# A change to a kernel

A Trainium2 kernel in Tile. Each change is traced through the code before it is run; then its result is given, and at the end why.

## The inputs

From the reference program:

~~~python
D_MODEL = 1024
BATCH = 1
SEQ = 512
DEPTH = 1
CHUNK = 64
Q_BLOCK = 128
DA_HEADS = 4
DA_HEAD_DIM = 64
DA_WIDTH = DA_HEADS * 2 * DA_HEAD_DIM
SB_HEADS = 8
SB_HEAD_DIM = 64
SB_WIDTH = SB_HEADS * SB_HEAD_DIM
MIX_WIDTH = DA_WIDTH + SB_WIDTH
IN_WIDTH = 3 * DA_WIDTH + 3 * SB_WIDTH
REL_BUCKETS = 32
REL_MAX_DIST = 128
N_GROUPS = 4
EXPERTS_PER_GROUP = 8
N_EXPERTS = N_GROUPS * EXPERTS_PER_GROUP
TOP_K = 2
EXPERT_HIDDEN = 512
MOE_BLOCK = 256
EPS = 1e-6
kernel_name = "hymba_diff_stickbreak_hmoe_block"
_drawn_inputs = setup_inputs
def setup_inputs(seed: int = 0) -> dict:
    key = jax.random.key(seed)
    ks = jax.random.split(key, 24)
    f32 = jnp.float32
    nrm = lambda k, shape, s: jax.random.normal(k, shape, f32) * s
    gain = lambda k, shape: 1.0 + 0.02 * jax.random.normal(k, shape, f32)
    return {
        "x": jax.random.normal(ks[0], (BATCH, SEQ, D_MODEL), f32),
        "g_attn": gain(ks[1], (DEPTH, D_MODEL)),
        "w_in": nrm(ks[2], (DEPTH, D_MODEL, IN_WIDTH), D_MODEL ** -0.5),
        "qn_g": gain(ks[3], (DEPTH, DA_HEAD_DIM)),
        "kn_g": gain(ks[4], (DEPTH, DA_HEAD_DIM)),
        "lam_q1": nrm(ks[5], (DEPTH, DA_HEAD_DIM), 0.1),
        "lam_k1": nrm(ks[6], (DEPTH, DA_HEAD_DIM), 0.1),
        "lam_q2": nrm(ks[7], (DEPTH, DA_HEAD_DIM), 0.1),
        "lam_k2": nrm(ks[8], (DEPTH, DA_HEAD_DIM), 0.1),
        "subln_g": gain(ks[9], (DEPTH, 2 * DA_HEAD_DIM)),
        "sb_out_g": gain(ks[10], (DEPTH, SB_HEAD_DIM)),
        "rel_bias": nrm(ks[11], (REL_BUCKETS, DA_HEADS), 0.5),
        "w_o": nrm(ks[12], (DEPTH, MIX_WIDTH, D_MODEL), MIX_WIDTH ** -0.5),
        "g_ffn": gain(ks[13], (DEPTH, D_MODEL)),
        "w_router_g": nrm(ks[14], (DEPTH, D_MODEL, N_GROUPS), D_MODEL ** -0.5),
        "b_router_g": nrm(ks[15], (DEPTH, N_GROUPS), 0.01),
        "w_router_e": nrm(ks[16], (DEPTH, D_MODEL, N_EXPERTS), D_MODEL ** -0.5),
        "b_router_e": nrm(ks[17], (DEPTH, N_EXPERTS), 0.01),
        "w1": nrm(ks[18], (DEPTH, N_EXPERTS, D_MODEL, EXPERT_HIDDEN), D_MODEL ** -0.5),
        "w3": nrm(ks[19], (DEPTH, N_EXPERTS, D_MODEL, EXPERT_HIDDEN), D_MODEL ** -0.5),
        "w2": nrm(ks[20], (DEPTH, N_EXPERTS, EXPERT_HIDDEN, D_MODEL), EXPERT_HIDDEN ** -0.5),
    }
def setup_inputs(seed=0):
    import zlib
    import numpy as np
    out = dict(_drawn_inputs(seed))
    spreads = {}
    factors = {'qn_g': 2.784,
     'kn_g': 3.315,
     'lam_q1': 64.0,
     'subln_g': 10.544,
     'sb_out_g': 8.513,
     'b_router_g': 64.0,
     'b_router_e': 29.975,
     'g_ffn': 5.13}
    for name, (base, spread) in spreads.items():
        noise = np.random.default_rng([zlib.crc32(name.encode()), seed]).standard_normal(out[name].shape)
        drawn = base * np.exp(spread * noise) if base else spread * noise
        out[name] = __import__('jax').numpy.asarray(drawn.astype(out[name].dtype))
    for name, factor in factors.items():
        out[name] = (out[name] * factor).astype(out[name].dtype)
    return out
~~~

## The kernel

This version passes the check below. Parts that the changes do not touch are left out, as marked.

~~~python
from contextlib import ExitStack
from functools import partial
import numpy as np
import concourse.bass as bass
import concourse.tile as tile
from concourse import mybir
from concourse._compat import with_exitstack
F32 = mybir.dt.float32
F32R = mybir.dt.float32r
BF16 = mybir.dt.bfloat16
I32 = mybir.dt.int32
U32 = mybir.dt.uint32
# ... lines 13 to 17 left out
P = 128
SEQ = 512
D = 1024
NT = SEQ // P
# ... lines 22 to 27 left out
class Weave:
    def __init__(self):
        self.gens, self.due, self.tick = [], [], 0
    def add(self, gen):
        self.gens.append(gen)
    def later(self, n, fn):
        self.due.append((self.tick + n, fn))
# ... lines 35 to 39 left out
    def step(self):
# ... lines 41 to 43 left out
        for _, fn in now:
            fn()
        while self.gens:
            try:
                next(self.gens[0])
# ... lines 49 to 52 left out
    def fill(self, n):
        for _ in range(n):
            self.step()
    def flush(self):
        while self.due:
            now, self.due = sorted(self.due, key=lambda d: d[0]), []
            for _, fn in now:
                fn()
def run(*gens):
    gens = list(gens)
    while gens:
        for g in list(gens):
            try:
                next(g)
# ... lines 67 to 69 left out
def tile_block(ctx: ExitStack, tc: tile.TileContext, a: dict, out: bass.AP):
    nc = tc.nc
    const = ctx.enter_context(tc.tile_pool(name="const", bufs=1, side="left"))
    dram = ctx.enter_context(tc.tile_pool(name="dram", bufs=1, space=DRAM))
    psum = ctx.enter_context(tc.tile_pool(name="psum", bufs=2, space=PSUM))
    def bank(tag, shape=(P, 512), name=None):
        return psum.tile(list(shape), F32, tag=tag, name=name or f"ps_{tag}")
    pool_w8 = tc.alloc_tile_pool(name="w8", bufs=1, side="left", reuse_waits="tile")
    pool_q8 = tc.alloc_tile_pool(name="q8", bufs=1, side="left", reuse_waits="tile")
    pool_raw = tc.alloc_tile_pool(name="raw", bufs=1, side="left", reuse_waits="tile")
    pool_r = tc.alloc_tile_pool(name="rt", bufs=1, side="left", reuse_waits="tile")
    pool_at = tc.alloc_tile_pool(name="at", bufs=1, side="left", reuse_waits="tile")
    pool_mx = tc.alloc_tile_pool(name="mx", bufs=1, side="right", reuse_waits="tile")
    mix_a = pool_mx.tile([P, 2, 2, NT, 2, P], F32R, tag="ma", name="mix_a", bufs=1)
    mix_b = [pool_mx.tile([P, 2, NT, 2, P], F32R, tag="mb", name="mix_b", bufs=2) for _ in range(2)]
# ... lines 85 to 90 left out
    pool_ht = tc.alloc_tile_pool(name="ht", bufs=1, side="right", reuse_waits="tile")
# ... lines 92 to 99 left out
    for _ in range(2):
# ... lines 101 to 124 left out
    def split_pieces(i, eng):
        wh = pool_w8.tile([P, 2048], F32R, tag="w_h", name="w_h", bufs=2)
        wl = pool_w8.tile([P, 2048], F32R, tag="w_l", name="w_l", bufs=2)
        if i == N_IN + 4:
            wh, wl = (w.rearrange("p (k c) -> p k c", k=2) for w in (wh, wl))
            part = lambda w, n: w[:, :, 256 * n:256 * n + 256]
        else:
            wh, wl = (w.rearrange("p (k c) -> p k c", c=256) for w in (wh, wl))
            part = lambda w, n: w[:, 2 * n:2 * n + 2]
        split[i] = (wh, wl)
        def high(n):
            nc.scalar.copy(part(wh, n), raw[i, n])
        def low(n):
            eng.tensor_tensor(part(wl, n), raw[i, n], part(wh, n).bitcast(F32), op=ALU.subtract)
            load_w()
        return [lambda f=f, n=n: f(n) for j, _, n in PIECES if j == i for f in (high, low)]
# ... lines 141 to 154 left out
    for m in range(2):
        rows = slice(64 * m, 64 * m + 64)
        nc.sync.dma_start(gqk[rows, 0:1], col(a["qn_g"], 64))
        nc.sync.dma_start(gqk[rows, 1:2], col(a["kn_g"], 64))
    ident = const.tile([P, P], F32, name="ident")
    ones_f = const.tile([P, P], F32, name="ones_f")
    nc.vector.memset(ones_f, 1.0)
    nc.gpsimd.affine_select(ident, ones_f, pattern=[[1, P]], compare_op=ALU.is_equal, fill=0.0,
# ... lines 163 to 165 left out
    def keep_clock(n, tag="mm"):
        pb = bank(tag, (P, P))
        for _ in range(n):
# ... lines 169 to 175 left out
    sqs = [quad("kh", F32).rearrange("p a b c -> p a (b c)") for _ in range(2)]
# ... lines 177 to 187 left out
    def turn_x(t, *between):
        for h in range(2):
            pb = bank("tr")
            for k in range(4):
                c = (4 * h + k) * P
                nc.tensor.transpose(pb[:, k * P:(k + 1) * P], sqs[t][:, c:c + P], ident)
            ph = pb.rearrange("p (k t) -> p k t", k=4)
            dh = hTh[:, t, 4 * h:4 * h + 4]
            nc.scalar.copy(dh, ph)
            for f in between[h:h + 1]:
                f()
            nc.vector.tensor_tensor(hTl[:, t, 4 * h:4 * h + 4], ph, dh.bitcast(F32),
                                    op=ALU.subtract)
# ... lines 201 to 214 left out
    bt = pool_q8.tile([P, 4, 512], F32, tag="bt", name="bt")
# ... lines 216 to 225 left out
    def bias_rows():
        nc.vector.tensor_scalar(gsub, gsub, 0.8, None, op0=ALU.mult)
        for c0, c1 in ((0, 512), (512, 640)):
            pb = bank("o")
            nc.tensor.matmul(pb[:4, :c1 - c0], lhsT=rb, rhs=oh_rel[:, c0:c1], start=True, stop=True)
            nc.scalar.mul(vneg[:, c0:c1], pb[:4, :c1 - c0], -1.0)
        nc.sync.dma_start(vdram, vneg.unsqueeze(1).to_broadcast([4, P, 640]))
    def with_split(i, bundles, at=(5, 6, 7, 8, 9, 10, 11, 12)):
        todo = None
        for n, b in enumerate(bundles):
# ... lines 236 to 239 left out
            yield b
        for f in todo or []:
            f()
    def rows_bundles(lh, ll, w, t0, pb, order, first_k=True, last_k=True):
        wh, wl = w
        for u in range(2):
            for n, k in enumerate(order):
                st, sp = first_k and n + u == 0, last_k and n == len(order) - 1 and u == 1
                for x, y, first, last in ((ll, wh, st, False), (lh, wl, False, False), (lh, wh, False, sp)):
                    nc.tensor.matmul(pb[:, u], lhsT=x(t0 + u, k), rhs=y[:, k], start=first, stop=last,
                                     skip_group_check=True)
                if n % 2 == 1:
                    yield
    def cols_bundles(w, c, pb):
        wh, wl = w
        cs = slice(c * P, (c + 1) * P)
        for k in range(KC):
# ... lines 257 to 261 left out
            yield
    def halves(e):
        return slice(64 * e, 64 * e + 64), slice(64 - 64 * e, 128 - 64 * e)
    def put_q(qs, src, gain=None):
        g = [1.0 if gain is None else gain[halves(e)[0]] for e in range(2)]
        for e in range(2):
            hi, lo = halves(e)
            nc.scalar.activation(qs(hi, e), src(hi), AF.Copy, scale=g[e])
        def low():
            for e in range(2):
                hi, lo = halves(e)
                nc.vector.scalar_tensor_tensor(qs(lo, e), src(hi), g[e], qs(hi, e).bitcast(F32), op0=ALU.mult,
                                               op1=ALU.subtract)
        wv.chain((1, low))
    def put_k(kh, kl, src, gain=None):
        g = [1.0 if gain is None else gain[halves(e)[0]] for e in range(2)]
        for e in range(2):
            hi, lo = halves(e)
            nc.scalar.activation(kh(hi, e), src(hi), AF.Copy, scale=g[e])
        def low():
            for e in range(2):
                hi, lo = halves(e)
                nc.vector.scalar_tensor_tensor(kl(hi, e), src(hi), g[e], kh(hi, e).bitcast(F32), op0=ALU.mult,
                                               op1=ALU.subtract)
        def twin():
            for e in range(2):
                hi, lo = halves(e)
                nc.scalar.copy(kh(lo, e), kh(hi, e).bitcast(F32))
                nc.vector.tensor_copy(kl(lo, e), kl(hi, e).bitcast(F32))
        wv.chain((1, low), (1, twin))
    def make_v(i, res):
        v = pool_at.tile([P, NT, 256], F32, tag="v", name="v", bufs=2)
        res["v"] = v
        for t0 in (0, 2):
            pb = bank("mm", (P, 2, 256))
            yield from rows_bundles(lambda t, k: hTh[:, t, k], lambda t, k: hTl[:, t, k], split[i], t0, pb, range(KC))
            nc.scalar.copy(v[:, t0:t0 + 2], pb)
    def make_sb(i, n, res):
# ... lines 300 to 303 left out
        for c in range(2):
            pb = bank("mm")
            yield from cols_bundles(split[i], c, pb)
            src = lambda rows, pb=pb: pb[rows]
# ... lines 308 to 311 left out
            yield
    def make_da(i, n, res):
# ... lines 314 to 317 left out
        for t0 in (0, 2):
            pb = bank("mm", (P, 2, 256))
            yield from rows_bundles(lambda t, k: hTh[:, t, k], lambda t, k: hTl[:, t, k], split[i], t0, pb, range(KC))
# ... lines 321 to 323 left out
            rs = const.tile([P, 8], F32, tag="rs8", name="rs8", bufs=2)
            nc.scalar.activation(sq, flat, AF.Square)
            def total(ss=ss, sq=sq, rs=rs):
                nc.vector.reduce_sum(ss, sq, axis=AX.X)
                rstd_of(rs, ss, 64, 8)
            def norm(sq=sq, flat=flat, rs=rs):
                nc.vector.tensor_tensor(sq, flat, rs.unsqueeze(2).to_broadcast([P, 8, 64]), op=ALU.mult)
            def turn(t0=t0, sq=sq):
                sqf = sq.rearrange("p (u h g) d -> p u h (g d)", u=2, h=2)
                pt = bank("tr", (P, 2, 256))
                for h in range(2):
                    for u in range(2):
                        nc.tensor.transpose(pt[:, h, u * P:(u + 1) * P], sqf[:, u, h], ident)
                cs = slice(t0 * P, (t0 + 2) * P)
                src = lambda rows: pt[rows]
                if n == "q":
                    put_q(lambda r, e: res["q"][r, e, :, cs], src, gqk[:, 0:1])
                else:
                    put_k(lambda r, e: res["k"][0][r, e, :, cs], lambda r, e: res["k"][1][r, e, :, cs], src,
                          gqk[:, 1:2])
            wv.chain((1, total), (4, norm), (7, turn))
    def mix_out(*parts):
        for dh, dl, pb, gain in parts:
            nc.scalar.activation(dh, pb, AF.Copy, scale=gain)
        def low():
            for dh, dl, pb, gain in parts:
                nc.vector.scalar_tensor_tensor(dl, pb, gain, dh.bitcast(F32), op0=ALU.mult, op1=ALU.subtract)
        wv.chain((1, low))
    def scores(r, c, e, i):
# ... lines 353 to 355 left out
        pb = bank("sc")
# ... lines 357 to 359 left out
    def transposed(src, i, pool):
        n = (i + 1) * P
        pb = bank("tr")
        for j in range(i + 1):
            nc.tensor.transpose(pb[:, j * P:(j + 1) * P], src[:, j * P:(j + 1) * P], ident)
        dst = pool.tile([P, NT, P], F32, tag="pT", name="pT", bufs=3)
        nc.scalar.copy(dst[:, :i + 1], pb[:, :n].rearrange("p (j t) -> p j t", t=P))
        return dst
    def head_norm(o, src, sq, groups, width, after, gap=6):
        ss = const.tile([P, 8], F32, tag="ho", name="ho", bufs=2)[:, :groups]
        rs = const.tile([P, 8], F32, tag="hr", name="hr", bufs=2)[:, :groups]
        nc.scalar.activation(sq, src, AF.Square)
        def total():
            nc.vector.reduce_sum(ss, sq, axis=AX.X)
            rstd_of(rs, ss, width, groups)
        def norm():
            nc.vector.tensor_tensor(o, src, rs.unsqueeze(2).to_broadcast([P, groups, width]), op=ALU.mult)
        wv.chain((1, total), (4, norm), (gap, after))
    mixed = []
    def sb_tasks(pool, j, r):
        sigs, ats, pos = {}, {}, {}
        def weights(c, i, e):
            n = (i + 1) * P
            z = scores(r, c, e, i)
            sig, nsig = (pool.tile([P, SEQ + 1], F32, tag="p", name="p", bufs=8) for _ in range(2))
# ... lines 385 to 392 left out
            nc.vector.tensor_tensor_scan(rev, rev, ones_f[:, 0:1].to_broadcast([P, n + 1]), 1.0,
# ... lines 394 to 396 left out
        def values(c, i, e):
            if (i % 2, c, e) == (1, 0, 0):
                pos[i // 2] = bank("o", (P, 2, 2, 2, 64))
# ... lines 400 to 406 left out
            if (c, e) == (1, 1) and (single or i % 2 == 0):
                n = 1 if single else 2
                o = pool_at.tile([P, 8, 64], F32, tag="on", name="on", bufs=2)[:, :4 * n]
                def turn():
                    pb = bank("tr", (P, n, 2, P))
                    for u in range(n):
                        for cc in range(2):
                            nc.tensor.transpose(pb[:, u, cc], o[:, 4 * u + 2 * cc:4 * u + 2 * cc + 2]
                                                .rearrange("p e d -> p (e d)"), ident)
                    m = mixes[2 + j][:, :, i:i + n]
                    mix_out((m[:, 0], m[:, 1], pb, gsb))
                    mixed.append((j, i))
                po = pos[i // 2][:, i % 2:i % 2 + n]
                head_norm(o, po.rearrange("p u c e d -> p (u c e) d"), o, 4 * n, 64, turn, 6 if i else 3)
        def turn_w(c, i, e):
            ats[c, i, e] = transposed(sigs.pop((c, i, e)), i, pool)
        return [(weights, None, turn_w, values, (c, i, e)) for i in reversed(range(NT)) for c in range(2)
                for e in range(2)]
    neg_lam = const.tile([P, 1], F32, name="neg_lam")
    def make_lambda():
# ... lines 427 to 432 left out
        nc.vector.tensor_tensor(neg_lam, s2[:, 1:2], s2[:, 0:1], op=ALU.subtract)
        nc.vector.tensor_scalar(neg_lam, neg_lam, -0.2, None, op0=ALU.add)
    def da_tasks(pool, j, r):
        ps, ws, rcs, pos, outs = {}, {}, {}, {}, {}
        def weights(i, h):
# ... lines 438 to 443 left out
            for m in range(2):
# ... lines 445 to 451 left out
                p.append(e)
            ps[i, h] = (p, sm, rc, cf)
        def combine(i, h):
# ... lines 455 to 462 left out
        def values(i, h):
            if i % 2 == 0 and h == 0:
                pos[i // 2] = bank("o", (P, 2, 2, P))
                outs[i // 2] = pool_at.tile([P, 2, 2, P], F32, tag="on", name="on", bufs=2)
# ... lines 467 to 472 left out
            if i % 2 == 1 and h == 1:
                o4 = outs[i // 2].rearrange("p h u d -> p (h u) d")
                sq = pool.tile([P, SEQ + 1], F32, tag="p", name="p", bufs=8)[:, :SEQ].rearrange("p (g d) -> p g d", g=4)
                def turn():
                    pb = bank("tr", (P, 2, 2, P))
                    for hh in range(2):
                        for u in range(2):
                            nc.tensor.transpose(pb[:, hh, u], o4[:, 2 * hh + u], ident)
                    m = mixes[j][:, :, i - 1:i + 1]
                    mix_out(*((m[:, 0, :, hh], m[:, 1, :, hh], pb[:, hh], gsub) for hh in range(2)))
                head_norm(o4, o4, sq, 4, P, turn, 8)
        return [(weights, combine, turn_w, values, (i, h)) for i in range(NT) for h in range(2)]
# ... lines 485 to 505 left out
    w1 = a["w1"][0].rearrange("e (h p r) f -> e h p (r f)", h=2, p=P)
    w3 = a["w3"][0].rearrange("e (h p r) f -> e h p (r f)", h=2, p=P)
# ... lines 508 to 511 left out
    slots, ring, both = [("xs", "e0", 1), ("xs", "e1", 1), ("q8", "bt", 1)], [0], []
# ... lines 513 to 516 left out
    slots.append(("mx", "mb", 2))
    def ring_tile():
        pool, tag, bufs = slots[ring[0] % len(slots)]
        ring[0] += 1
        if tag == "ma":
            if ring[0] > len(slots):
                return ring_tile()
            if not both:
                both.append(pools[pool].tile([P, 2, 2048], F32, tag=tag, name=tag, bufs=bufs))
# ... lines 526 to 528 left out
    def hidden_order(p):
        a, b = range(2), ("w1", "w3")
        return [(n, h) for h in a for n in b] if p == 0 else [(n, h) for n in b for h in a]
    def load_parts(p):
        last = p == NP - 1
        t = {}
        for n, h in hidden_order(p) + [("w2", 0), ("w2", 1)]:
            src = {"w1": w1, "w3": w3, "w2": w2c if last else w2}[n]
            cuts = 2 if last and n + str(h) in ("w31", "w20", "w21") else 1
            for c in range(cuts):
                for e in range(2):
                    if c == 0:
                        t[n, h, e] = ring_tile()
                    dst, part = t[n, h, e], src[2 * p + e, h]
# ... lines 543 to 546 left out
                    if n == "w2":
                        nc.sync.dma_start(dst[:, :, cs], part[:, :, cs])
                    else:
                        nc.sync.dma_start(dst[:, cs], part[:, cs])
                    if c == cuts - 1:
                        yield t
        yield t
    loads = load_parts(0)
    x_tile = []
    def open_x():
        pool_ht.release()
        pools["xs"] = tc.alloc_tile_pool(name="xs", bufs=1, side="right", reuse_waits="tile")
# ... lines 559 to 561 left out
        x_tile.append(xs)
        next(loads), next(loads)
        pools["xs"].seal()
    def add_x(t0, nt, c0, pb):
        w = 512 // nt
        acc = x_tile[0][:, t0:t0 + nt, c0:c0 + w]
        nc.vector.tensor_tensor(acc, pb, acc, op=ALU.add)
    def out_first(c):
        if c == 0:
            open_x()
        for ks in (range(4), range(4, KF)) if c == 0 else (range(KF),):
            for t0 in (0, 2):
                pb = bank("mm", (P, 2, 256))
                yield from rows_bundles(mix_high, mix_low, split[N_IN + c], t0, pb, ks)
# ... lines 576 to 580 left out
    before, ones_b = tmp([P, P], "before", BF16), tmp([P, P], "ones_b", BF16)
    iota_s = const.tile([P, SLOTS], F32, name="iota_s")
    def router_loads():
# ... lines 584 to 595 left out
        nc.gpsimd.affine_select(before, ones_f, pattern=[[1, P]], compare_op=ALU.is_gt, fill=0.0,
                                base=0, channel_multiplier=-1)
        nc.gpsimd.memset(ones_b, 1.0)
        def gains():
            for n, c0, w in (("w_router_g", 0, 4), ("w_router_e", 4, 32)):
                nc.vector.tensor_tensor(wr[:, :, c0:c0 + w], parts[n].rearrange("p h (r c) -> p (h r) c", r=4),
                                        gfp.rearrange("p h r -> p (h r)").unsqueeze(2).to_broadcast([P, KC, w]),
# ... lines 603 to 608 left out
    def half_turn(t, h):
        xh = x_tile[0][:, t, h * 512:(h + 1) * 512]
        pb = bank("tr")
        xp = xh.rearrange("p (b r) -> p r b", r=4)
        for r in range(4):
            nc.tensor.transpose(pb[:, r * P:(r + 1) * P], xp[:, r], ident)
        x2T[2 * t + h] = pool_raw.tile([P, 4, P], F32, tag="w_raw", name="x2T", bufs=4)
        nc.scalar.copy(x2T[2 * t + h], pb.rearrange("p (k t) -> p k t", k=4))
    def squares(t):
        for h in range(2):
            sq2 = pool_at.tile([P, 512], F32, tag="qn", name="sq2", bufs=2)
            nc.scalar.activation(sq2, x_tile[0][:, t, h * 512:(h + 1) * 512], AF.Square, accum_out=ssq[:, t, h:h + 1])
    def norm_after(n, t):
        for _ in range(n):
            yield
# ... lines 624 to 628 left out
    def logits(t):
        pl = bank("sc", (P, 36))
        for k in range(KC):
# ... lines 632 to 634 left out
            if k == 3:
                yield
        nc.vector.scalar_tensor_tensor(lg[:, t], pl, rstd2[:, t:t + 1], rbias, op0=ALU.mult, op1=ALU.add)
        yield
    def out_last(t):
        wh, wl = split[N_IN + 4]
        for h in range(2):
            pb = bank("mm")
            for k in range(2):
# ... lines 644 to 648 left out
                yield
# ... lines 650 to 656 left out
    def route(t):
        s = slice(t, t + 1)
        nc.vector.reduce_max(gm[:, s], lg[:, t, 0:4], axis=AX.X)
        yield
        nc.vector.scalar_tensor_tensor(eq[:, t], lg[:, t, 0:4], gm[:, s], desc, op0=ALU.is_ge, op1=ALU.mult)
        yield
        nc.vector.reduce_max(gi[:, s], eq[:, t], axis=AX.X)
        yield
        nc.vector.tensor_scalar(pen[:, t], eq[:, t], gi[:, s], -1.0, op0=ALU.is_equal, op1=ALU.add)
        yield
        nc.vector.scalar_tensor_tensor(le[:, t].rearrange("p (g e) -> p g e", g=4),
                                       pen[:, t].unsqueeze(2).to_broadcast([P, 4, 8]), BIG, lge[:, t],
                                       op0=ALU.mult, op1=ALU.add)
        yield
        nc.vector.max(m8[:, t], le[:, t])
        yield
        nc.vector.max_index(i8[:, t], m8[:, t], le[:, t])
        yield
        nc.vector.tensor_copy(idx[:, t], i8[:, t, 0:2])
        yield
        nc.vector.tensor_scalar(a1[:, t], iota_e, idx[:, t, 0:1], None, op0=ALU.is_equal)
        yield
# ... lines 679 to 686 left out
    def match(oh, rk, ts_):
        n = ts_.stop - ts_.start
        nc.vector.tensor_tensor(oh[:, ts_], rk[:, ts_].unsqueeze(3).to_broadcast([P, n, 2, SLOTS]),
                                iota_s.unsqueeze(1).unsqueeze(1).to_broadcast([P, n, 2, SLOTS]), op=ALU.is_equal)
    def gather_part(px, oh, h, ts_):
        for t in ts_:
            x2 = x_tile[0][:, t, h * 512:(h + 1) * 512].rearrange("p (b r) -> p r b", r=4)
            one = oh[:, t].rearrange("p e s -> p (e s)").bitcast(F32)
            for r in range(4):
                nc.tensor.matmul(px[h][:, r], lhsT=x2[:, r], rhs=one, start=(t == NT - 1 and r == 0),
                                 stop=(t == 0 and r == 3), skip_group_check=True)
    def turn_x2(t):
        half_turn(t, 0)
        yield
        half_turn(t, 1)
        yield
    def router_first():
        for _ in range(3):
            next(loads)
        yield from out_last(3)
        squares(3)
        yield from out_last(2)
        norm_done(3)
        squares(2)
        last = out_last(1)
        for t in (3, 2):
            half_turn(t, 0)
            yield
            next(last)
            yield
            half_turn(t, 1)
            yield
            next(last)
            yield
        for _ in last:
            yield
        norm_done(2)
        squares(1)
    for c in range(4):
        wv.add(with_split(N_IN + c, out_first(c), at=(2, 3, 4, 5, 6, 7, 8, 9)))
    wv.add(router_first())
    pool_w = tc.alloc_tile_pool(name="pw", bufs=1, side="left", reuse_waits="tile")
    small_loads()
    wv.fill(2)
    turn_x(1)
    nc.gpsimd.tensor_scalar(gqk[:, 0:1], gqk[:, 0:1], -0.125, None, op0=ALU.mult)
    scale(2)
    square(3)
    wv.fill(4)
    turn_x(2)
    scale(3)
    wv.fill(4)
    turn_x(3)
    wv.fill(8)
    bias_rows()
    wv.fill(8)
    nc.sync.dma_start(bt, bass.AP(tensor=vdram.tensor, offset=vdram.offset + 127,
                                    ap=[[639, P], [640 * P, 4], [1, 512]]))
    wv.fill(20)
    nc.vector.memset(bt[0:64, :, 448:512], BIG)
    make_lambda()
    wv.fill(2)
    tasks = (da_tasks(pool_w, 0, res["da", 0]) + da_tasks(pool_w, 1, res["da", 1])
             + sb_tasks(pool_w, 0, res["sb", 0]) + sb_tasks(pool_w, 1, res["sb", 1]))
    fills = [6] * 16 + [2] * 15 + [3] + [4] * 4 + [3] * 12 + [4] * 4
    also = {n: [lambda: next(loads)] for n in (40, 42, 44, 46, 48, 49, 50)}
    also[34] = [router_loads]
    attention(tasks, lambda n: fills[n], lambda n: 3, lambda n: [f() for f in also.get(n, ())])
    while (1, 0) not in mixed:
        wv.step()
    wv.fill(3)
    xs = x_tile[0]
    while wv.step():
        pass
    run(out_last(0))
    norm_done(1)
    run(logits(3))
    run(turn_x2(1))
    squares(0)
    run(logits(2))
    run(route(3), route(2), norm_after(2, 0))
    run(turn_x2(0))
    pool_w.release()
    pool_at.release()
    pools["n"] = tc.alloc_tile_pool(name="experts", bufs=1, side="right", reuse_waits="tile")
# ... lines 772 to 778 stand in the diff
    run(logits(1))
    run(logits(0))
    count(3), count(2)
    def half_match(n, t):
        for _ in range(n):
            yield
        place(t)
        match(oh0, rank[:, :, 0:2], slice(t, t + 2))
    keep_clock(12)
    run(route(1), route(0), half_match(0, 2))
    px = [bank("tr", (P, 4, P)) for _ in range(2)]
    gather_part(px, oh0, 0, (3, 2))
    count(1), count(0)
    gather_part(px, oh0, 1, (3, 2))
    ahead = load_parts(1)
# ... lines 794 to 803 stand in the diff
    nc.vector.tensor_tensor(ge, lg[:, :, 0:4], gm.unsqueeze(2).to_broadcast([P, NT, 4]), op=ALU.subtract)
    nc.vector.tensor_tensor(e2[:, :, 0], m8[:, :, 1], m8[:, :, 0], op=ALU.subtract)
    nc.scalar.activation(ge, ge, AF.Exp)
    nc.scalar.activation(e2[:, :, 0], e2[:, :, 0], AF.Exp)
    nc.vector.tensor_tensor(a2, act, a1, op=ALU.subtract)
    nc.vector.reduce_sum(gs, ge, axis=AX.X)
    nc.vector.scalar_tensor_tensor(den, e2[:, :, 0], 1.0, gs, op0=ALU.add, op1=ALU.mult)
    nc.vector.reciprocal(den, den)
    nc.vector.tensor_tensor(e2[:, :, 1], e2[:, :, 0], den, op=ALU.mult)
    nc.vector.tensor_tensor(a1, a1, den.unsqueeze(2).to_broadcast([P, NT, NE]), op=ALU.mult)
    nc.vector.tensor_tensor(a2, a2, e2[:, :, 1:2].to_broadcast([P, NT, NE]), op=ALU.mult)
    nc.vector.tensor_tensor(gate, a1, a2, op=ALU.add)
    gate_hl = small([P, NT, NE, 2], "gate_hl", F32R)
    nc.vector.tensor_copy(gate_hl[:, :, :, 0], gate)
    nc.vector.tensor_tensor(gate_hl[:, :, :, 1], gate, gate_hl[:, :, :, 0].bitcast(F32), op=ALU.subtract)
    for s in range(NT):
        nc.tensor.matmul(pr[:, NT], lhsT=ones_b, rhs=act[:, s], start=(s == 0), stop=(s == NT - 1))
    cmax = tmp([P, 1], "cmax")
    nc.vector.reduce_max(cmax, pr[:, NT], axis=AX.X)
    cint = small([P, 1], "cint", I32)
    nc.vector.tensor_scalar(cint, cmax, -1.0, None, op0=ALU.add)
    nc.vector.tensor_scalar(cint, cint, 6, None, op0=ALU.arith_shift_right)
    pool_r.release()
    pool_raw.release()
    work = tc.alloc_tile_pool(name="work", bufs=1, side="left", reuse_waits="tile")
    def wk(tag, shape, dt=F32, bufs=1):
        return work.tile(list(shape), dt, tag=tag, name=tag, bufs=bufs)
    def one_hot(rk):
        oh = pools["n"].tile([P, NT, 2, SLOTS], F32R, tag="oh", name="oh", bufs=1)
        match(oh, rk, slice(0, NT))
        return oh
    def dispatch(oh, gt, px=None):
        ohs = [oh[:, t].rearrange("p e s -> p (e s)") for t in range(NT)]
        d = {"px": px}
        def gather(h, ts_=tuple(reversed(range(NT)))):
# ... lines 839 to 901 stand in the diff
                for f in next(between, ()):
                    f()
            if (n, h) == ("w1", 1):
                sl = swish(ph, d)
        return gated(sl, ph, d)
    def swish(ph, d):
        sl = wk("sl", [P, HID], bufs=1)
        nc.scalar.activation(sl, ph["w1"], AF.Silu, scale=d["rsl"])
        return sl
    def gated(sl, ph, d):
        for c in (slice(0, 256), slice(256, 512)):
            nc.vector.scalar_tensor_tensor(sl[:, c], ph["w3"][:, c], d["rsl"], sl[:, c], op0=ALU.mult, op1=ALU.mult)
        return sl
    def turn_hidden(sl):
        pb = bank("o", (P, 4, P))
# ... lines 917 to 924 stand in the diff
        nc.vector.scalar_tensor_tensor(yl, py, gsl, yh.bitcast(F32), op0=ALU.mult, op1=ALU.subtract)
    def new_y():
        return wk("yh", [P, 2, 512], F32R), wk("yl", [P, 2, 512], F32R)
    def output_product(py, ht, j, c, e, w):
        nc.tensor.matmul(py[c][64 * e:64 * e + 64], lhsT=ht[:, j, 64 * e:64 * e + 64], rhs=w,
                         start=(j == 0), stop=(j == 3))
    def outputs(t, ht, gsl, between):
        between = iter(between)
        py = [bank("sc") for _ in range(2)]
        for h in range(2):
            for jj in range(2):
                for c in range(2):
                    for e in range(2):
                        output_product(py, ht, 2 * h + jj, c, e,
                                       t["w2", h, e][:, jj * D + c * 512:jj * D + c * 512 + 512])
                    for f in next(between, ()):
                        f()
        return put_both(py, gsl)
    def put_both(py, gsl):
        yh, yl = new_y()
        for c in range(2):
            put_y(yh[:, c], yl[:, c], py[c], gsl)
        return yh, yl
    sums = []
    def combine(y, oht, c, ts_=range(NT), first=False):
        yh, yl = y
        if not sums:
            sums.append(pool_mx.tile([P, NT, D], F32, tag="ma", name="sums", bufs=1))
        cs = slice(c * 512, (c + 1) * 512)
        for t in ts_:
            pc = bank("o")
            nc.tensor.matmul(pc, lhsT=oht[:, t], rhs=yl[:, c], start=True, stop=False)
            nc.tensor.matmul(pc, lhsT=oht[:, t], rhs=yh[:, c], start=False, stop=True)
            nc.vector.tensor_tensor(sums[0][:, t, cs], pc, (xs if first else sums[0])[:, t, cs], op=ALU.add)
    def overflow():
        turn = [0]
        def half_slot(src):
            turn[0] += 1
            w = wk("yh" if turn[0] % 2 else "yl", [P, 1024])
            nc.gpsimd.dma_start(w, src)
            return w
        with tc.If(rounds > 0):
            with tc.For_i(0, rounds, 1):
                nc.vector.tensor_scalar(rank, rank, -float(SLOTS), None, op0=ALU.add)
                with tc.For_i(0, NP, 1) as iv:
                    rk, gt = wk("ork", [P, NT, 2]), wk("ogt", [P, NT, 2, 2])
                    nc.vector.tensor_copy(rk, rank[:, :, bass.ds(iv * 2, 2)])
                    nc.vector.tensor_copy(gt, gate_hl[:, :, bass.ds(iv * 2, 2)].bitcast(F32))
                    dd = dispatch(one_hot(rk), gt.rearrange("p t e h -> p t (e h)"))
                    dd["finish"]()
                    for h in range(2):
                        dd["gather"](h)
                        dd["take"](h)
                    ph = {n: bank("mm") for n in ("w1", "w3")}
                    for n, h in hidden_order(1):
                        for e in range(2):
                            src = (w1 if n == "w1" else w3)[bass.ds(iv * 2 + e, 1), h].rearrange("o p f -> p (o f)")
                            for r in range(0, 4, 2):
                                w = half_slot(src[:, r * HID:(r + 2) * HID])
                                for u in range(2):
                                    hidden_product(ph, dd, n, h, r + u, e, w[:, u * HID:(u + 1) * HID])
                    ht = turn_hidden(gated(swish(ph, dd), ph, dd))
                    py = [bank("sc") for _ in range(2)]
                    for h in range(2):
                        for e in range(2):
                            src = w2[bass.ds(iv * 2 + e, 1), h].rearrange("o p j d -> p (o j) d")
                            for jj in range(2):
                                w = half_slot(src[:, jj])
                                for c in range(2):
                                    output_product(py, ht, 2 * h + jj, c, e, w[:, c * 512:c * 512 + 512])
                    y = put_both(py, dd["gsl"])
                    for c in range(2):
                        combine(y, dd["oht"], c)
    def pair_dispatch(p, oh=None, px=None):
        if oh is None:
            oh = one_hot(rank[:, :, 2 * p:2 * p + 2])
        return dispatch(oh, gate_hl[:, :, 2 * p:2 * p + 2].bitcast(F32).rearrange("p t e h -> p t (e h)"), px)
    d = pair_dispatch(0, oh0, px)
    d["gather"](0, (1, 0))
# ... lines 1004 to 1015 stand in the diff
            rounds = nc.values_load(cint[0:1, 0:1], min_val=0, max_val=7)
        if not last:
            for nxt in ahead if p == 0 else load_parts(p + 1):
                pass
        early = not last and p != pause
        during, after = [[] for _ in range(16)], [[] for _ in range(8)]
        if p == 0:
            def first_gather(d=d):
                d["gather"](1, (1, 0))
# ... lines 1025 to 1053 stand in the diff
                combine(*prev, c)
            prev = None
            overflow()
            begin(p + 1)
            nd = following[p + 1]
            nd["finish"]()
            for h in range(2):
                nd["gather"](h)
                nd["take"](h)
        tiles, d = nxt, following[p + 1]
    keep_clock(3, "sc")
    yh, yl = new_y()
    TAIL = ("p0", "p1", "s0", "p2", "s1", "p3", "s2", "s3")
    pieces = [(c, c + 256) for c in range(0, D, 256)]
    def last_product(c0, c1):
        h, n = c0 // 512, c1 - c0
        cs = slice(c0 % 512, c0 % 512 + n)
        py = bank("sc")[:, :n]
        for j in range(4):
            for e in range(2):
                w = tiles["w2", h, e].rearrange("p (j d) -> p j d", j=4)
                nc.tensor.matmul(py[64 * e:64 * e + 64], lhsT=ht[:, j, 64 * e:64 * e + 64], rhs=w[:, j, cs],
                                 start=(j == 0), stop=(j == 3))
        put_y(yh[:, h, cs], yl[:, h, cs], py, d["gsl"])
    def last_sum(c0, c1):
        stores = (1, 3) if c0 >= 512 else (3,)
        h, n = c0 // 512, c1 - c0
        cs = slice(c0 % 512, c0 % 512 + n)
        tags = ("tr", "tr", "sc", "o") if c1 == D else ("mm", "o", "mm", "o")
        pcs = [bank(tag)[:, :n] for tag in tags]
        for t in range(NT):
            nc.tensor.matmul(pcs[t], lhsT=d["oht"][:, t], rhs=yh[:, h, cs], start=True, stop=False)
        for t in range(NT):
            nc.tensor.matmul(pcs[t], lhsT=d["oht"][:, t], rhs=yl[:, h, cs], start=False, stop=True)
            acc = sums[0][:, t, c0:c1]
            nc.vector.tensor_tensor(acc, pcs[t], acc, op=ALU.add)
            if t in stores:
                first = max([0] + [s + 1 for s in stores if s < t])
                nc.sync.dma_start(out[0, first * P:(t + 1) * P, c0:c1].rearrange("(t p) d -> p t d", p=P),
                                  sums[0][:, first:t + 1, c0:c1])
    for f, i in TAIL:
        (last_product if f == "p" else last_sum)(*pieces[int(i)])
    pools["n"].release()
    pools["xs"].release()
    pool_mx.release()
    work.release()
    pool_q8.release()
    pool_w8.release()
_STARTS = [(-511, 15), (-90, 14), (-63, 13), (-45, 12), (-31, 11), (-22, 10), (-15, 9), (-11, 8),
           (-7, 7), (-6, 6), (-5, 5), (-4, 4), (-3, 3), (-2, 2), (-1, 1), (0, 0),
           (1, 17), (2, 18), (3, 19), (4, 20), (5, 21), (6, 22), (7, 23), (8, 24), (12, 25), (16, 26),
           (23, 27), (32, 28), (46, 29), (64, 30), (91, 31)]
def rel_onehot():
    rel = np.arange(-511, 129)
    oh = np.zeros((32, 640), np.float32)
    for i, (s, b) in enumerate(_STARTS):
        e = _STARTS[i + 1][0] if i + 1 < len(_STARTS) else 129
        oh[b, (rel >= s) & (rel < e)] = 1.0
    return oh
_INS = ['x', 'g_attn', 'w_in', 'qn_g', 'kn_g', 'lam_q1', 'lam_k1', 'lam_q2', 'lam_k2', 'subln_g',
        'sb_out_g', 'rel_bias', 'w_o', 'g_ffn', 'w_router_g', 'b_router_g', 'w_router_e', 'b_router_e',
        'w1', 'w3', 'w2']
def kernel(**inputs):
    import concourse.bacc as bacc
    from concourse.bass_utils import run_bass_kernel_spmd
    nc = bacc.Bacc("TRN2", target_bir_lowering=False, num_devices=1)
    arrays, aps = {}, {}
    data = {n: np.ascontiguousarray(inputs[n]) for n in _INS}
    data["rel_onehot"] = rel_onehot()
    for n, v in data.items():
        arrays[f"in_{n}"] = v
        aps[n] = nc.dram_tensor(f"in_{n}", v.shape, mybir.dt.from_np(v.dtype), kind="ExternalInput").ap()
    out = nc.dram_tensor("out", (1, SEQ, D), F32, kind="ExternalOutput").ap()
    with tile.TileContext(nc) as tc:
        tile_block(tc, aps, out)
    r = run_bass_kernel_spmd(nc, [arrays], core_ids=[0])
    return r.results[0]["out"]
~~~

## The check

Each version is built for the chip and then run in the instruction-level simulator with its race detector on. The run must end, and the outputs must be finite and agree with the reference within bounds. A version can fail by a data race, a semaphore race, a deadlock, NaN or inf, wrong values, a read of memory that it has not written, or a refusal by the build. The simulator fills memory that was never written with NaN and refuses most reads of bytes that still belong to an earlier tile. Tile gives a tile its slot at its first write; tiles of one tag take their slots in the order in which the code first writes them, while other ready work may be reordered; a deadlock over slots is found when the kernel is built.

## Change 1, to the kernel above

~~~diff
--- before.py
+++ after.py
@@ -772,7 +772,8 @@
     for tiles in loads:
         pass
     small = lambda shape, name, dt=F32: pools["n"].tile(list(shape), dt, name=name)
-    turner = small([P, NT, P + 6], "turner", F32R)
+    ident_r = small([P, P], "ident_r", F32R)
+    scales = small([P, NT, 6], "scales", F32R)
     pr = bank("o", (P, NT + 1, NE))
     rank = small([P, NT, NE], "rank")
     oh0 = pools["n"].tile([P, NT, 2, SLOTS], F32R, tag="oh", name="oh", bufs=1)
@@ -794,10 +795,10 @@
     for _ in range(8):
         next(ahead)
     run(half_match(0, 0))
-    nc.gpsimd.tensor_copy(turner[:, :, :P], ident.unsqueeze(1).to_broadcast([P, NT, P]))
+    nc.gpsimd.tensor_copy(ident_r, ident)
     rs = rstd2.unsqueeze(2)
-    nc.gpsimd.tensor_copy(turner[:, :, P + 4:P + 5], rs)
-    nc.gpsimd.tensor_tensor(turner[:, :, P + 5:], rs, turner[:, :, P + 4:P + 5].bitcast(F32), op=ALU.subtract)
+    nc.gpsimd.tensor_copy(scales[:, :, 4:5], rs)
+    nc.gpsimd.tensor_tensor(scales[:, :, 5:], rs, scales[:, :, 4:5].bitcast(F32), op=ALU.subtract)
     ge = tmp([P, NT, 4], "ge")
     gs, e2, den = tmp([P, NT], "gs"), tmp([P, NT, 2], "e2"), tmp([P, NT], "den")
     gate, a2 = tmp([P, NT, NE], "gate"), tmp([P, NT, NE], "a2")
@@ -839,63 +840,69 @@
             if not d["px"]:
                 d["px"] = [bank("tr", (P, 4, P)) for _ in range(2)]
             gather_part(d["px"], oh, h, ts_)
-        def gather_halves():
-            d["px"] = []
-            for h in range(2):
-                pb = bank("sc")
-                for t in reversed(range(NT)):
-                    for q in range(2):
-                        part = wk("part", [P, 2, 256], F32R, bufs=2)
-                        whole = x_tile[0][:, t, h * 512:(h + 1) * 512].rearrange("p (b r) -> p r b", r=4)
-                        whole = whole[:, 2 * q:2 * q + 2]
-                        hi, lo = (part[:, m].rearrange("p (r b) -> p r b", r=2) for m in range(2))
-                        nc.scalar.copy(hi, whole)
-                        nc.vector.tensor_tensor(lo, whole, hi.bitcast(F32), op=ALU.subtract)
-                        yield
-                        for m in (1, 0):
-                            nc.tensor.matmul(pb[:, q * 256:q * 256 + 256], lhsT=ohs[t], rhs=part[:, m],
-                                             start=(t == NT - 1 and q == 0 and m == 1),
-                                             stop=(t == 0 and q == 1 and m == 0), skip_group_check=True)
-                st = wk("part", [P, 512], bufs=2)
-                nc.scalar.copy(st, pb)
-                yield
-                px = bank("tr", (P, 4, P))
-                for r in range(4):
-                    nc.tensor.transpose(px[:, r], st[:, r * P:(r + 1) * P], ident)
-                d["px"].append(px)
+        def prepare(n):
+            h, t, q = n // 8, NT - 1 - n // 2 % NT, n % 2
+            part = d[n] = wk("part", [P, 2, 256], F32R, bufs=2)
+            whole = x_tile[0][:, t, h * 512:(h + 1) * 512].rearrange("p (b r) -> p r b", r=4)[:, 2 * q:2 * q + 2]
+            hi, lo = (part[:, m].rearrange("p (r b) -> p r b", r=2) for m in range(2))
+            nc.scalar.copy(hi, whole)
+            nc.vector.tensor_tensor(lo, whole, hi.bitcast(F32), op=ALU.subtract)
+        def quarter(n, tag="sc"):
+            h, t, q = n // 8, NT - 1 - n // 2 % NT, n % 2
+            if n % 8 == 0:
+                d["rows"] = bank(tag)
+            for m in (1, 0):
+                nc.tensor.matmul(d["rows"][:, q * 256:q * 256 + 256], lhsT=ohs[t], rhs=d[n][:, m],
+                                 start=(n % 8 == 0 and m == 1), stop=(n % 8 == 7 and m == 0), skip_group_check=True)
+            if n + 2 < 16:
+                prepare(n + 2)
+            if n % 8 == 7:
+                d["st"] = wk("st", [P, 512])
+                nc.scalar.copy(d["st"], d["rows"])
+        def turn():
+            d["px"] = d["px"] or []
+            px = bank("tr", (P, 4, P))
+            for r in range(4):
+                nc.tensor.transpose(px[:, r], d["st"][:, r * P:(r + 1) * P], ident)
+            d["px"].append(px)
         def take(h):
             if h == 0:
                 d["xt"] = wk("xt", [P, KC, P])
             for r in (0, 2):
                 nc.vector.tensor_tensor(d["xt"][:, 4 * h + r:4 * h + r + 2], d["px"][h][:, r:r + 2],
                                         gfp[:, h, r:r + 2].unsqueeze(2).to_broadcast([P, 2, P]), op=ALU.mult)
-        def finish():
+        def finish(tag="mm"):
             oht = wk("oht", [P, NT, P], F32R, bufs=2)
             gsl = pools["n"].tile([P, 1], F32, tag="gsl", name="gsl", bufs=2)
             rsl = pools["n"].tile([P, 1], F32, tag="rsl", name="rsl", bufs=2)
             g4 = pools["n"].tile([P, NT, 6], F32, tag="g4", name="g4", bufs=2)
-            nc.scalar.copy(turner[:, :, P:P + 4], gt)
             for u in range(2):
-                pb = bank("tr", (P, 2, 256))
+                pb = bank(tag)
+                pt = pb[:, :2 * P].rearrange("p (t s) -> p t s", t=2)
+                pg = pb[:, 2 * P:2 * P + 12].rearrange("p (t s) -> p t s", t=2)
                 for t in range(2):
-                    nc.tensor.matmul(pb[:, t, :P + 6], lhsT=ohs[2 * u + t], rhs=turner[:, 2 * u + t], start=True,
-                                     stop=True)
-                nc.scalar.copy(oht[:, 2 * u:2 * u + 2], pb[:, :, :P])
-                nc.vector.tensor_copy(g4[:, 2 * u:2 * u + 2], pb[:, :, P:P + 6])
+                    nc.tensor.matmul(pt[:, t], lhsT=ohs[2 * u + t], rhs=ident_r, start=True, stop=True)
+                    nc.tensor.matmul(pg[:, t], lhsT=ohs[2 * u + t], rhs=scales[:, 2 * u + t], start=True, stop=True)
+                nc.scalar.copy(oht[:, 2 * u:2 * u + 2], pt)
+                nc.vector.tensor_copy(g4[:, 2 * u:2 * u + 2], pg)
             for e in range(2):
                 rows = slice(64 * e, 64 * e + 64)
                 nc.vector.reduce_sum(gsl[rows], g4[rows, :, 2 * e:2 * e + 2], axis=AX.XY)
             nc.vector.reduce_sum(rsl, g4[:, :, 4:6], axis=AX.XY)
             d["oht"], d["gsl"], d["rsl"] = oht, gsl, rsl
-        d["gather"], d["halves"], d["take"], d["finish"] = gather, gather_halves(), take, finish
+        nc.scalar.copy(scales[:, :, 0:4], gt)
+        for f in (gather, prepare, quarter, turn, take, finish):
+            d[f.__name__] = f
         return d
     def hidden_product(ph, d, n, h, r, e, w):
         nc.tensor.matmul(ph[n][64 * e:64 * e + 64], lhsT=d["xt"][:, 4 * h + r, 64 * e:64 * e + 64], rhs=w,
                          start=(h == 0 and r == 0), stop=(h == 1 and r == 3))
     def hidden(p, t, d, between):
-        ph = {n: bank("mm") for n in ("w1", "w3")}
+        ph = {}
         between = iter(between)
         for n, h in hidden_order(p):
+            if n not in ph:
+                ph[n] = bank("mm")
             for r in range(4):
                 for e in range(2):
                     hidden_product(ph, d, n, h, r, e, t[n, h, e][:, r * HID:(r + 1) * HID])
@@ -917,8 +924,8 @@
         ht = sl.rearrange("p (j t) -> p j t", j=4)
         for j in range(4):
             nc.tensor.transpose(pb[:, j], sl[:, j * P:(j + 1) * P], ident)
-            if j % 2:
-                nc.scalar.copy(ht[:, j - 1:j + 1], pb[:, j - 1:j + 1])
+        for j in (0, 2):
+            nc.scalar.copy(ht[:, j:j + 2], pb[:, j:j + 2])
         return ht
     def put_y(yh, yl, py, gsl):
         nc.scalar.activation(yh, py, AF.Copy, scale=gsl)
@@ -1004,12 +1011,10 @@
     d["take"](0)
     prev, following, pause = None, {}, 10
     def begin(p):
-        following[p] = pair_dispatch(p)
-    def gather_on(p, n=1):
-        for _ in range(n):
-            next(following[p]["halves"], None)
-    def finish(p):
-        following[p]["finish"]()
+        d = following[p] = pair_dispatch(p)
+        d["prepare"](0), d["prepare"](1)
+    def call(p, name, *args):
+        following[p][name](*args)
     for p in range(NP):
         last = p == NP - 1
         if p == 1:
@@ -1025,29 +1030,35 @@
                 d["take"](1)
             during[1] = [first_gather]
             during[6] = [d["finish"], partial(begin, 1)]
-            for n in range(6 + 1, 16):
-                during[n].append(partial(gather_on, 1, 2))
-        else:
-            if prev:
-                for n in range(8):
-                    during[4 + n].append(partial(combine, *prev, n // 4, (n % 4,), p == 1))
-            if early:
-                if p + 1 not in following:
+        elif prev:
+            for n in range(8):
+                during[3 + n].append(partial(combine, *prev, n // 4, (n % 4,), p == 1))
+        rest = []
+        if early:
+            if p + 1 in following:
+                work_on = [(n - 4, "quarter", n) for n in range(4, 16)] + [(5, "turn"), (16, "turn")]
+            else:
+                if p:
                     begin(p + 1)
-                for n in range(16):
-                    during[n].append(partial(gather_on, p + 1, 2 if n > 8 and n % 2 else 1))
+                n0 = 6 + 1 if p == 0 else 0
+                work_on = [(n0 + n * (15 - n0) // 16, "quarter", n) for n in range(16)]
+                work_on += [(2 + n0 + (15 - n0) // 2, "turn"), (16, "turn")]
+            for n, *what in work_on:
+                (during[n] if n < 16 else rest).append(partial(call, p + 1, *what))
         sl = hidden(p, tiles, d, during)
-        if early:
-            gather_on(p + 1, 100)
+        for f in rest:
+            f()
         ht = turn_hidden(sl)
         if last:
             break
         if early:
             nd = following[p + 1]
             nd["take"](0), nd["take"](1)
-            after[1] = [partial(finish, p + 1)]
+            nd["finish"]()
             if p + 2 < NP and p + 1 != pause:
-                after[1 + 1] = [partial(begin, p + 2)]
+                after[0].append(partial(begin, p + 2))
+                for n in range(4):
+                    after[4 + n].append(partial(call, p + 2, "quarter", n, "mm"))
         prev = outputs(tiles, ht, d["gsl"], after), d["oht"]
         if p == pause:
             for c in range(2):
~~~

### Trace

**1. Hunks in order.**
- Hunk 1: `turner` [P,NT,134] becomes `ident_r` [P,P] and `scales` [P,NT,6], both F32R and single-buffered.
- Hunk 2: GpSimd fills `ident_r` and columns 4 and 5 of `scales`.
- Hunk 3:
  - `gather_halves` is split into `prepare`, `quarter` and `turn`, with tags `part` (2), `st` (new, 1), `sc` or `mm`, and `tr`.
  - `finish(tag="mm")` takes its bank from `mm` instead of `tr`, and splits one product into two.
  - The copy of `gt` moves from `finish` into `dispatch`.
  - `hidden` takes its `mm` banks lazily.
- Hunk 4: the `turn_hidden` copies come after all four transposes.
- Hunk 5: `begin` also prepares quarters 0 and 1; `call` is new.
- Hunk 6: a new placement table `work_on`; `finish` moves ahead of `outputs`; quarters 0..3 run inside `outputs` on `mm`.

**2. `ident_r` and `scales`: who writes them first?**
`nc.gpsimd.tensor_copy(ident_r, ident)` and the copies into columns 4:5 and 5: stand before `pair_dispatch(0, oh0, px)`. Columns 0:4 come from `nc.scalar.copy(scales[:, :, 0:4], gt)` at the end of `dispatch`, after `gate_hl` is written. `finish` comes later and reads all six columns. All operands are in SBUF, so GpSimd may touch them. Every byte is written before its first read.

**3. Can one `scales` tile serve two pairs?**
- Pair 0's `gt` is copied at its dispatch. `during[6] = [d["finish"], partial(begin, 1)]` traces the reads before pair 1's copy.
- For p = 1, `nd["finish"]()` reads pair 2's columns before `after[0]` holds `begin(3)`.
- At p = 9, `p + 1 != pause` is false, so pair 11 is not begun.
- At p = 10, `overflow()` dispatches and finishes its own pairs, then `begin(11)` rewrites the columns and `nd["finish"]()` reads them.
- At p = 11, pair 12 is absent from `following`, so `begin(12)` runs after pair 11's finish.

Program order is right at each, and Tile turns the overlap into waits.

**4. Quarters and `part`.**
- n = 0: h = 0, t = 3, q = 0; start is set on m = 1.
- n = 7: t = 0, q = 1; stop is set on m = 0, and `st` is copied.
- n = 8: h = 1, t = 3, and a new `rows`.
- n = 15: t = 0, q = 1.

The second column half (q = 1, n = 1) has no start flag. The PSUM page says a start clears the written bits over the whole bank, so n = 1 finds clear bits and overwrites. `prepare(n + 2)` follows the matmuls that read `d[n]`, so two `part` slots suffice.

**5. Placement of `turn`.**
- p = 0, n0 = 7: quarter 7 lands at 7 + 56//16 = 10, quarter 8 at 11, quarter 15 at 14. The first `turn` is at 2 + 7 + 4 = 13, between the two `st` writes.
- p = 11, n0 = 0: quarter 7 at 6, quarter 15 at 14, first `turn` at 9.
- A pair already in `following`: quarter 7 at 3, `turn` at 5, quarter 15 at 11.

The second `turn` goes to `rest`. `st` is never overwritten before its turn is traced.

**6. `mm` across a middle trip, p = 2.**
The order of first writes is ph w1, ph w3, then two `finish` banks for pair 3 once `gated` has read both, then `rows` for pair 4 in `after[4]`. At p = 3, ph w1 takes the other slot. ph w3 begins at bundle 8, while `rows` is emptied by quarter 7 at `during[3]`. With two slots this order drains.

**7. `mm` on the first trip, p = 0. Is a slot free when `finish` runs?**
`hidden_order(0)` gives (w1,0), (w3,0), (w1,1), (w3,1). Each (n, h) has four r steps, and each step takes one entry of `during`.
- Bundles 0..3 write `ph["w1"]`, the first `mm` bank.
- Bundles 4..7 write `ph["w3"]`, the second. Lazy allocation does not help, since this write precedes entry 4.
- Entry 6 runs `d["finish"]` without an argument, so `finish(tag="mm")` calls `pb = bank(tag)` for a third `mm` tile.

`psum` is made with `bufs=2`, and `bank` passes no other count. The third tile needs `ph["w1"]` or `ph["w3"]` released.

**8. Can either be released first?**
- `ph["w1"]` is last read in `swish`: `nc.scalar.activation(sl, ph["w1"], AF.Silu, scale=d["rsl"])`.
- `d["rsl"]` is reduced from `g4`, which `nc.vector.tensor_copy(g4[:, 2 * u:2 * u + 2], pg)` fills from that third `mm` bank.
- `ph["w3"]` is last read in `gated`, which takes `d["rsl"]` and also `sl` from `swish`.

The chain closes: third `mm` bank → release of a `ph` bank → `swish` or `gated` → `rsl` → `g4` → third `mm` bank.

Can reordering break it? Suppose even that the remaining products (w1,1) and (w3,1) ran ahead, with `take(1)` in entry 1. They would still leave both banks unread, because the reads themselves need `rsl`. Before the change `finish` used `tr`, whose two px tiles are both read by `take` by entry 1, so this cycle is new.

**9. Could another call supply `rsl` for pair 0?**
`d["rsl"]` is set only in `finish`. Pair 0's only call is the one in `during[6]`; `nd["finish"]()` is for later pairs. No tag is given there. The cycle stands on every schedule.

**10. Remaining places.**
- `finish` in PSUM: `pt` uses columns 0..255 and `pg` columns 256..267 of one bank. Each product is a single start-and-stop matmul, so clearing bits damages no sum.
- `overflow`: `finish` uses `mm` before that loop body allocates `ph`, and no hidden bank is live there.
- `turn_hidden`: the copies write `ht`, which is `sl` itself, and now follow all transposes of `sl`. The overlap is tracked and the order is sound.
- Space: `turner` needed 2144 bytes per partition; the two replacements need 608, and `st` adds 2048 in `work`. The growth is small, and the total cannot be formed from the printed lines.

**11. Weighing.**
The values, flags and order of the new quarters hold up. The one fault is in the first pair: `finish` asks for a third `mm` bank while both are held by hidden sums whose readers need the result of that same `finish`. It does not depend on timing, and a cycle over slots is found when the kernel is built. The forecast is a deadlock reported at build, before any value is computed.

Verdict before the run: it deadlocks (chance of passing: 3 in 100).

### Result

The version deadlocked.

~~~text
DeadlockException: Deadlock detected!
Tile ps_mm_3923 (needed by I-3924, InstMatmult from kernel.py::884) is waiting for a slot of tag 'mm' of pool 'psum' (bufs=2); all of that tag's slots are held by ps_mm_3893, ps_mm_3912.
Tile bt_3889 (needed by I-3890, InstDMACopy from kernel.py::548) is waiting for a slot of tag 'bt' (without tag= or offset=, a tile's tag is its name) of pool 'q8' (bufs=1); all of that tag's slots are held by bt_2992.
If the tiles on a line above must be live at the same time, raise bufs= for their tag or give some of them another tag.
  line 1138, in kernel: with tile.TileContext(nc) as tc:
~~~

## Trying a fix

Step 8 found this cycle: `ps_mm_3923` is the third `mm` bank, asked for by pair 0's `finish` from `during[6]`, and `ps_mm_3893` and `ps_mm_3912` are the sums `ph["w1"]` and `ph["w3"]`. The wait on `bt_2992` is likely a weight load behind it. Pair 0 needs another tag.

~~~diff
--- before.py
+++ after.py
@@ -1030,5 +1030,5 @@
                 d["take"](1)
             during[1] = [first_gather]
-            during[6] = [d["finish"], partial(begin, 1)]
+            during[6] = [partial(d["finish"], "tr"), partial(begin, 1)]
         elif prev:
             for n in range(8):
~~~

Pair 0's two `tr` tiles are read by `take(0)` and `take(1)`, neither of which needs `rsl`, so both slots free for `finish`. Its readers fill `oht` and `g4`, freeing them for pair 1's `turn` in entry 13 and in `rest`. Later calls find both `mm` sums already read or absent. The risk is a fault that the deadlock hid, such as the wait on `bt_2992` having a second cause; it looks small. Chance of passing: 84 in 100.

The patched version passed the check.

The pass confirms that taking pair 0's `finish` banks from `tr` cures the fault, and that the wait on `bt` was no separate deadlock. It does not show how the patched version behaves on a chip, where it was not run. For pair 0 alone the patch gives up the move to `mm`: the banks of pair 1's `turn` again share `tr` with that `finish`. The code shows no other call that needs mending.

## Why change 1 failed

The deciding rule is two slots per tag, from `bufs=2` in the code and from the message: a third tile needs every use of one of the first two to run, so none of those uses may depend on the third. Before the change `finish` drew on `tr`, whose readers need no `rsl`. Later pairs may keep `mm`, because `nd["finish"]()` stands after `turn_hidden`.

On a chip. The build stops while the instructions are being ordered, so no program exists and nothing reaches a chip.

The trace in hindsight. Steps 7 and 8 decided it, and step 9 correctly found that nothing else supplies pair 0's `rsl`. The result settles the deadlock. The pass of the patched version supports the closures in steps 3 to 6 and 10, since it keeps those lines, though no run tested a hunk alone. The trace did not foresee the `bt` line, which went away with the cycle and so was a consequence. The verdict of a deadlock rested on printed lines; the space depends on lines left out, and the pass shows that it suffices.

To carry over. When a helper's tile tag is changed, list at each call the tiles of that tag still live; where they hold all of its slots, check that the uses of at least one of them do not wait, directly or through other work, for the helper; a default tag that suits later trips may not suit the first.
